# A change to a kernel

A Trainium2 kernel in raw Bass. Each change is traced through the code before it is run; then its result is given, and at the end why.

## The inputs

From the reference program:

~~~python
D_MODEL = 1024
BATCH = 1
SEQ = 512
DEPTH = 2
N_EVEN = (DEPTH + 1) // 2
N_ODD = DEPTH // 2
D_FF = 2816
RMS_EPS = 1e-6
ROPE_THETA = 10000.0
GLA_HEADS = 4
GLA_DK = 64
GLA_DV = 128
GLA_GATE_RANK = 16
GLA_GATE_TAU = 16.0
GLA_CHUNK = 64
POOL_WINDOWS = (2, 4, 8, 16)
POOL_GROUPS = 4
POOL_GROUP_DIM = 128
POOL_DIM = POOL_GROUPS * POOL_GROUP_DIM
ATT_HEADS = 8
ATT_KV_HEADS = 2
ATT_HEAD_DIM = 128
IDX_HEADS = 4
IDX_DIM = 64
TOPK_MAX = 256
Q_BLOCK = 128
EVEN_SIZES = (GLA_HEADS * GLA_DK, GLA_HEADS * GLA_DK, GLA_HEADS * GLA_DV, GLA_HEADS * GLA_DV, GLA_GATE_RANK, POOL_DIM)
EVEN_IN = sum(EVEN_SIZES)
EVEN_SPLITS = tuple(int(s) for s in np.cumsum(EVEN_SIZES)[:-1])
EVEN_MIX = GLA_HEADS * GLA_DV + POOL_DIM
ODD_SIZES = (ATT_HEADS * ATT_HEAD_DIM, ATT_KV_HEADS * ATT_HEAD_DIM, ATT_KV_HEADS * ATT_HEAD_DIM, IDX_HEADS * IDX_DIM, IDX_DIM, IDX_HEADS)
ODD_IN = sum(ODD_SIZES)
ODD_SPLITS = tuple(int(s) for s in np.cumsum(ODD_SIZES)[:-1])
CHUNK = 64
def setup_inputs(seed=0):
    out = dict(first_inputs(seed))
    for name, value in second_inputs(seed + 1).items():
        if name != "x":
            out[name + "_2"] = value
    return out
def setup_inputs(seed=0):
    import zlib
    import numpy as np
    out = dict(_drawn_inputs(seed))
    spreads = {}
    factors = {'ffn1_norm': 3.213,
     'ffn2_norm': 4.175,
     'gla_out_norm': 14.901,
     'pool_scale': 10.645,
     'final_norm': 2.782,
     'ada_b_2': 3.18,
     'a_norm_w_2': 3.113,
     'b_qn_w_2': 8.0,
     'b_kn_w_2': 8.0}
    for name, (base, spread) in spreads.items():
        noise = np.random.default_rng([zlib.crc32(name.encode()), seed]).standard_normal(out[name].shape)
        drawn = base * np.exp(spread * noise) if base else spread * noise
        out[name] = __import__('jax').numpy.asarray(drawn.astype(out[name].dtype))
    for name, factor in factors.items():
        out[name] = (out[name] * factor).astype(out[name].dtype)
    return out
~~~

## The kernel

This version passes the check below. Parts that the changes do not touch are left out, as marked.

~~~python
from contextlib import ExitStack
import concourse.bass as bass
from concourse import mybir
ALU = mybir.AluOpType
ACT = mybir.ActivationFunctionType
AX = mybir.AxisListType
F32 = mybir.dt.float32
F32R = mybir.dt.float32r
I32 = mybir.dt.int32
P = 128
T = 512
D = 1024
KT = D // P
TT = T // P
FF = 2816
FT = FF // P
# ... lines 17 to 19 left out
ROPE_THETA = 10000.0
# ... lines 21 to 25 left out
POOL_GROUPS = 4
# ... lines 27 to 31 left out
FOX_HEADS, FOX_DH = 16, 64
INV_BLOCK = 16
INV_PART = 64
RAW, SPLIT, BANKS = 4, 4, 4
AHEAD = 3
# ... lines 37 to 47 left out
BASE, _b, _t = {}, 0, 0
for _n, _nb, _nt in STAGES:
    BASE[_n] = (_b, _t)
# ... lines 51 to 55 left out
        first = BASE[f"ffn{f}"][0] + AHEAD
# ... lines 57 to 60 left out
R_FFN1, R_MIX, R_FFN2, R_FINAL, R_NORM2, R_FINAL2 = 0, 16, 32, 48, 56, 72
R_GLAN, R_POOLS, R_GATEB, R_GDNN, R_C, R_QN, R_KN, R_INV128, R_INV64 = 80, 84, 88, 90, 91, 99, 100, 101, 102
R_CONV, R_ADAB = P, 2 * P
class Steps:
    def __init__(self, sem, names, lead=0):
        self.sem, self.names, self.n, self.lead = sem, list(names), len(names), lead
# ... lines 67 to 73 left out
    def after(self, name, turn=0):
# ... lines 75 to 79 left out
def first_and_second_block(nc, a, out):
    with ExitStack() as ctx:
        def sem(name):
            return ctx.enter_context(nc.semaphore(name))
# ... lines 84 to 88 left out
        hres = sb("hres", KT * T)
        x_hi, x_lo = sb("x_hi", KT * T, F32R), sb("x_lo", KT * T, F32R)
# ... lines 91 to 111 left out
        ident, ones, ones64 = sb("ident", P), sb("ones", P), sb("ones64", P)
        swap128, swap64 = sb("swap128", P), sb("swap64", P)
        not_above, in_block, off_block = sb("not_above", P), sb("in_block", P), sb("off_block", P)
        par = sb("par", 3 * P)
        ada_hi = nc.alloc_sbuf_tensor_at("ada_hi", [P, T], F32, offset=cursor[0])
        chunk_T = sb("chunk_T", P)
        gate_w = sb("gate_w", 256, parts=16)
# ... lines 119 to 122 left out
        pool_w = sb("pool_w", POOL_GROUPS * P)
        small = sb("small", 80)
        eps_c, half_pi, nfox_b, dt_b, neg_a, eps2_c, eps_q = (small[:, k:k + 1] for k in range(7))
# ... lines 126 to 131 left out
        stage_rows = [tile(f"stage_rows{k}", 16 + k) for k in range(3)]
        x_in = tile("x_in", 0, 8)
        causal = tile("causal", 20)[:, 0:P]
        bank = [ctx.enter_context(nc.psum_tensor(f"bank{k}", [P, T], F32)) for k in range(8)]
        w_loaded = [sem(f"w_loaded{s}") for s in range(RAW)]
        part_loaded = sem("part_loaded")
        w_hi_done = sem("w_hi_done")
# ... lines 139 to 148 stand in the diff
        mean_done, std_done, rs_done = sem("mean_done"), sem("std_done"), sem("rs_done")
        diag_done, rstd_in_bank, rstd_done = sem("diag_done"), sem("rstd_in_bank"), sem("rstd_done")
        final_in_bank = sem("final_in_bank")
        xn_done, x_hi_done, x_ready = sem("xn_done"), sem("x_hi_done"), sem("x_ready")
# ... lines 153 to 162 left out
        def load_raw(sp, raw, src, i=0, n=0, cols=(0, P), kts=KT):
            sp.wait_ge(w_lo_done, raw + 1 + i * n)
            dst = w_raw[raw % RAW].rearrange("p (k c) -> p k c", c=P)[:, 0:kts, cols[0]:cols[1]]
            sp.dma_start(dst, src).then_inc(w_loaded[raw % RAW], 16)
        def load(sp, b, src, i=0, n=0, cols=(0, P), kts=KT):
            load_raw(sp, raw_of(b), src, i, n, cols, kts)
        def load_parts(sp, b, before, parts):
            raw = raw_of(b)
            sp.wait_ge(w_lo_done, raw + 1)
            for k, (src, (c0, c1)) in enumerate(parts):
                dst = w_raw[raw % RAW].rearrange("p (k c) -> p k c", c=P)[:, :, c0:c1]
                if k < len(parts) - 1:
                    sp.dma_start(dst, src).then_inc(part_loaded, 16)
                    sp.wait_ge(part_loaded, 16 * (before + k + 1))
                else:
                    sp.dma_start(dst, src).then_inc(w_loaded[raw % RAW], 16)
        def loaded(raw, i=0, n=0):
            return w_loaded[raw % RAW], 16 * (raw // RAW + 1) + i * (16 * n // RAW)
        def split_hi(act, b, i=0, n=0, raws=None):
            raw = raw_of(b)
            act.wait_ge(*loaded(raw, i, n if raws is None else raws))
            act.wait_ge(block_done, b + 1 + i * n)
            act.activation(w_hi[b % SPLIT][:], w_raw[raw % RAW][:], ACT.Copy).then_inc(w_hi_done, 1)
        def split_lo(dve, b, i=0, n=0):
            dve.wait_ge(w_hi_done, b + 1 + i * n)
            s = b % SPLIT
            dve.tensor_tensor(w_lo[s][:], w_raw[raw_of(b) % RAW][:], w_hi[s][:].bitcast(F32), ALU.subtract).then_inc(w_lo_done, 1)
        def products(pe, b, out, rhs_hi, rhs_lo, kts, first, last, i=0, n=0, part=None, parts=2, raws=None):
            if not part:
                pe.wait_ge(w_lo_done, RAW + raw_of(b) + 1 + i * (n if raws is None else raws))
            s = b % SPLIT
            for kk, kt in enumerate(kts):
                if part is not None and kk // (KT // parts) != part:
                    continue
                w = slice(kk * P, kk * P + P)
                for m, (lhs, rhs) in enumerate(((w_hi[s], rhs_hi), (w_hi[s], rhs_lo), (w_lo[s], rhs_hi))):
                    mm = pe.matmul(out, lhs[:, w], rhs(kt), start=first and kk == 0 and m == 0,
                                   stop=last and kk == len(kts) - 1 and m == 2)
            if part is None or part == parts - 1:
                mm.then_inc(block_done, 1)
        def x_of(buf):
            return lambda kt: buf[:, kt * T:kt * T + T]
        def weight_cols(w, i, k0=0, k1=KT):
            return w.rearrange("(k p) n -> p k n", p=P)[:, k0:k1, i]
        def in_turns(eng, count, body):
# ... lines 208 to 214 left out
            for u in range(4 * turns, count):
                body(u, 0, 0)
        def project_sp(sp, w, b0, count, col0):
# ... lines 218 to 233 stand in the diff
                    for u in range(4):
                        one(u, i, 4)
                for u in range(count // 4 * 4, count):
                    one(u, 0, 0)
        def first_product(pe, run, b0, t0):
            pe.wait_ge(tile_free, t0 + 1)
            for k in range(KT):
                pe.wait_ge(x_ready, KT * run + k + 1)
                products(pe, b0, bank[t0 % BANKS][:], x_of(x_hi), x_of(x_lo), range(KT), True, True, part=k, parts=KT)
        def project_dve(dve, b0, t0, count, take):
            def one(u, i, n):
                split_lo(dve, b0 + u + AHEAD, i, n)
                dve.wait_ge(block_done, SPLIT + b0 + u + 1 + i * n)
                take(u + i * n, bank[(t0 + u) % BANKS][:]).then_inc(tile_free, 1)
# ... lines 248 to 250 left out
        def down_sp(sp, w, b0, kts):
            parts = cuts(kts)
# ... lines 253 to 265 left out
        def down_pe(pe, b0, t0, kts, hi, lo, h_sem, h_count):
            parts = cuts(kts)
# ... lines 268 to 275 left out
        def down_dve(dve, b0, t0, kts, scale, after=None):
            n = len(cuts(kts))
            for q in range(KT):
# ... lines 279 to 285 left out
                dve.scalar_tensor_tensor(r, bank[(t0 + q) % BANKS][:], s, r, ALU.mult, ALU.add).then_inc(tile_free, 1)
# ... lines 287 to 289 left out
        def square_act(act, r, k, ready, count0):
            act.wait_ge(ready, count0 + k)
            if k == 0:
                if r == W_NORM:
                    act.wait_ge(sw_made, 1)
                if r:
                    act.wait_ge(mean_done, r)
                act.wait_ge(*ada_idle(r))
            if k >= 3:
                act.wait_ge(sum_added, (KT - 2) * r + k - 2)
                if r == W_NORM:
                    act.wait_ge(sum_added_w, k - 2)
            x = hres[:, k * T:k * T + T]
            act.activation((sq[k % 2] if k else sumsq)[:], x, ACT.Square).then_inc(squared, 1)
            if r == W_NORM:
                act.activation((sq_w[k % 2] if k else sumsq_w)[:], x, ACT.Square, scale=sw[:, k:k + 1]).then_inc(squared_w, 1)
        def ada_idle(r):
            return ada_added, 1 + 3 * 4 * ADA_TURNS * (2 if r >= W_NORM else 1 if r >= 4 else 0)
        def sums_pool(pool, r):
            for k in range(1, KT - 1):
                pool.wait_ge(squared, KT * r + k + 1)
                if k > 1:
                    pool.wait_ge(sum_added, (KT - 2) * r + k - 1)
                pool.tensor_tensor(sumsq[:], sumsq[:], sq[k % 2][:], ALU.add).then_inc(sum_added, 1)
                if r == W_NORM:
                    pool.wait_ge(squared_w, k + 1)
                    if k > 1:
                        pool.wait_ge(sum_added_w, k - 1)
                    pool.tensor_tensor(sumsq_w[:], sumsq_w[:], sq_w[k % 2][:], ALU.add).then_inc(sum_added_w, 1)
        def mean_pe(pe, r):
# ... lines 320 to 322 left out
            if r == W_NORM:
                pe.wait_ge(sum_added_w, KT - 2)
                for t in range(TT):
                    pe.matmul(bank[4][:, TT + t:TT + t + 1], sumsq_w[:, t * P:t * P + P], ones[:, 0:1], start=False, stop=False, skip_group_check=True)
            pe.wait_ge(squared, KT * (r + 1))
            for t in range(TT):
                mm = pe.matmul(bank[4][:, t:t + 1], sq[1][:, t * P:t * P + P], ones[:, 0:1], start=False, stop=True, skip_group_check=True)
            if r == W_NORM:
                pe.wait_ge(squared_w, KT)
# ... lines 332 to 339 stand in the diff
                std = act.activation(std4[:, TT:2 * TT], bank[4][:, TT:2 * TT], ACT.Sqrt, bias=eps2_c, scale=1.0 / D)
            std.then_inc(std_done, 1)
        def rs_dve(dve, r):
# ... lines 343 to 359 left out
        def spread_pe(pe, r):
            if r == W_NORM:
                pe.wait_ge(diag_done, spreads(r) - 1)
                pe.matmul(bank[4][:], ones[:], diag[0][:], start=True, stop=True).then_inc(rstd_in_bank, 1)
                pe.wait_ge(diag_done, spreads(r))
                pe.matmul(bank[6][:], ones[:], diag[1][:], start=True, stop=True).then_inc(final_in_bank, 1)
            else:
                pe.wait_ge(diag_done, spreads(r))
                pe.matmul(bank[4][:], ones[:], diag[0][:], start=True, stop=True).then_inc(rstd_in_bank, 1)
        def fold_hi(act, gain, k, ready, count0):
            act.wait_ge(ready, count0 + k)
            x = slice(k * T, k * T + T)
            act.activation(x_hi[:, x], hres[:, x], ACT.Copy, scale=gain[:, k:k + 1]).then_inc(x_hi_done, 1)
# ... lines 373 to 377 left out
        def fold_dve(dve, gain, run, ready, count0):
            def after(k):
                dve.wait_ge(ready, count0 + k)
                dve.wait_ge(x_hi_done, KT * run + k + 1)
                x = slice(k * T, k * T + T)
                dve.scalar_tensor_tensor(x_lo[:, x], hres[:, x], gain[:, k:k + 1], x_hi[:, x].bitcast(F32),
                                         ALU.mult, ALU.subtract).then_inc(x_ready, 1)
            return after
        def weights_act(act):
            act.wait_ge(sw_squared, 1)
            act.activation(sw[:], sw[:], ACT.Sqrt, bias=eps_c).then_inc(sw_made, 1)
# ... lines 389 to 395 left out
        def norm_act(act, r, run, shift):
            std_act(act, r)
            for k in range(KT):
                act.wait_ge(xn_done, KT * (run - FOLDED) + k + 1)
                act.activation(x_hi[:, k * T:k * T + T], xn[k % 2][:], ACT.Identity, bias=shift[:, k:k + 1]).then_inc(x_hi_done, 1)
        def norm_dve(dve, r, run, gain, shift):
            spread_dve(dve, r)
            dve.wait_ge(rstd_in_bank, r + 1)
            def low(k):
                dve.wait_ge(x_hi_done, KT * run + k + 1)
                hi = x_hi[:, k * T:k * T + T].bitcast(F32)
                dve.scalar_tensor_tensor(x_lo[:, k * T:k * T + T], xn[k % 2][:], shift[:, k:k + 1], hi,
                                         ALU.add, ALU.subtract).then_inc(x_ready, 1)
            for k in range(KT):
                if k >= 2:
                    low(k - 2)
                    dve.wait_ge(x_ready, KT * run + k - 1)
# ... lines 413 to 415 left out
            low(KT - 1)
        def final_norm_dve(dve):
            dve.wait_ge(final_in_bank, 1)
            for k in range(KT):
                x = hres[:, k * T:k * T + T]
                dve.scalar_tensor_tensor(x, x, par[:, R_FINAL + k:R_FINAL + k + 1], bank[6][:], ALU.mult, ALU.mult).then_inc(normed, 1)
# ... lines 422 to 434 stand in the diff
                with sp.Fori(0, turns) as i:
                    for u in range(4):
                        own(AHEAD + u, i, 4, 8)
                        load_raw(sp, raw_of(b0 + AHEAD + u) + 1, weight_cols(a["ada_w_2"][m], bass.ds(i * (4 * P) + u * P, P)), i, 8)
            o0 = AHEAD + 4 * turns
            with sp.Fori(0, (2 * FT - o0) // 4) as i:
                for u in range(4):
                    own(o0 + u, i, 4, 4)
            for o in range(o0 + (2 * FT - o0) // 4 * 4, 2 * FT):
                own(o)
            down_sp(sp, wo, b0 + 2 * FT, FT)
# ... lines 446 to 470 left out
        def ada_column(pe, f, u, i=0, turns=0):
# ... lines 472 to 474 left out
            pe.matmul(bank[5][:, bass.ds(i * 4 + (4 * turns + u), 1)], ada_sum[u % 4][:], ones[:, 0:1], start=True, stop=True).then_inc(ada_summed, 1)
        def ada_dve(dve, f):
# ... lines 477 to 479 left out
            dve.tensor_tensor(mod[:, n * m:n * m + n], bank[5][:, 0:n], par[:, R_ADAB + n * m:R_ADAB + n * m + n], ALU.add).then_inc(mod_done, 1)
            dve.wait_ge(mod_done, m + 1)
            s = 3 * KT * m + KT
            dve.scalar_tensor_tensor(gain2[:, m * KT:m * KT + KT], mod[:, s:s + KT], 1.0,
                                     par[:, R_NORM2 + m * KT:R_NORM2 + m * KT + KT], ALU.add, ALU.mult).then_inc(gain_done, 1)
            if m == 0:
                dve.wait_ge(gain_done, 1)
# ... lines 487 to 496 stand in the diff
                        ada_column(pe, f, *column)
                    pe.wait_ge(tile_free, t0 + o + 1 + i * 4)
                    products(pe, b0 + o, bank[(t0 + o) % BANKS][:], x_of(x_hi), x_of(x_lo), range(KT), True, True, i, 4, raws=raws)
                first_product(pe, run, b0, t0)
                mean_pe(pe, r)
                one(1)
                spread_pe(pe, r)
                one(2)
                one(3)
                with pe.Fori(0, ADA_TURNS - 1) as i:
                    for u in range(4):
                        one(4 + u, i, raws=8, column=(u, i))
                for u in range(4):
                    one(4 * ADA_TURNS + u, column=(u, 0, ADA_TURNS - 1))
                with pe.Fori(0, FT // 2 - ADA_TURNS - 1) as i:
                    for u in range(4):
                        one(4 * ADA_TURNS + 4 + u, i)
            down_pe(pe, b0 + 2 * FT, t0 + 2 * FT, FT, h_hi, h_lo, h_ready, FT * f + FT)
# ... lines 515 to 521 left out
        def ffn_act(act, f, r, after):
            b0, t0 = BASE[f"ffn{f}"]
            folded_act(act, r)
            def turn(o0, raws, turn0, i, ada):
                for s in range(2):
                    pair = FT * f + 2 * turn0 + s + 1
                    split_hi(act, b0 + o0 + 2 * s + AHEAD, i, 4, raws)
                    act.wait_ge(tile_free, BANKS + t0 + o0 + 2 * s + 1 + i * 4)
                    act.activation(gate_s[s][:], gate_s[s][:], ACT.Silu).then_inc(silu_done, 1)
                    split_hi(act, b0 + o0 + 2 * s + 1 + AHEAD, i, 4, raws)
                    act.wait_ge(prod_done, pair + i * 2)
# ... lines 533 to 541 stand in the diff
                    o = o0 + 2 * s
                    split_lo(dve, b0 + o + AHEAD, i, 4)
                    if ada:
                        ada_multiply(dve, f, 2 * s, i)
                    dve.wait_ge(block_done, SPLIT + b0 + o + 1 + i * 4)
                    dve.tensor_tensor(gate_s[s][:], bank[(t0 + o) % BANKS][:], rstd[:], ALU.mult).then_inc(tile_free, 1)
                    split_lo(dve, b0 + o + 1 + AHEAD, i, 4)
                    if ada:
                        ada_multiply(dve, f, 2 * s + 1, i)
                    dve.wait_ge(block_done, SPLIT + b0 + o + 2 + i * 4)
                    dve.tensor_tensor(prod[s][:], bank[(t0 + o + 1) % BANKS][:], rstd[:], ALU.mult).then_inc(tile_free, 1)
                    dve.wait_ge(silu_done, pair + i * 2)
                    dve.wait_ge(tile_free, BANKS + t0 + o + 2 + i * 4)
                    dve.tensor_tensor(prod[s][:], prod[s][:], gate_s[s][:], ALU.mult).then_inc(prod_done, 1)
                    dve.wait_ge(h_hi_done, pair + i * 2)
                    h = col(i * 2 + 2 * turn0 + s)
                    dve.tensor_tensor(h_lo[:, h], prod[s][:], h_hi[:, h].bitcast(F32), ALU.subtract).then_inc(h_ready, 1)
            ffn_turns(dve, f, turn)
            if ada_of(f):
                ada_dve(dve, f)
            down_dve(dve, b0 + 2 * FT, t0 + 2 * FT, FT, 0.5, after)
# ... lines 563 to 568 left out
        class Gla:
# ... lines 570 to 598 left out
            pool = Steps(sem("gla_pool"), ["ones", "reset"] + [n for g in (3, 2, 1, 0) for n in gla_windows(g)])
# ... lines 600 to 618 left out
        def gla_pe(pe, run, r):
# ... lines 620 to 663 left out
            def squares_summed(h):
                pe.wait_ge(*G.act.after(f"sq{h}"))
                pe.wait_ge(*(G.act.after(f"ln{h - 2}") if h >= 2 else G.dve.after(f"add1{(6, 5)[h]}")))
                pe.matmul(bank[6 + h % 2][:], ones[:], G.o_sq[h % 2][:], start=True, stop=True).then_inc(*s.done(f"sum{h}"))
            def pooled(g):
                pe.wait_ge(*G.act.after(f"ln{5 - g}" if g >= 2 else f"oc{3 - g}"))
                pe.wait_ge(*G.pool.after(f"less{g}"))
                pe.matmul(gla_pooled(g)[:], pool_w[:, g * P:g * P + P], G.u[g][:], start=True, stop=True).then_inc(*s.done(f"pw{g}"))
# ... lines 672 to 677 left out
            pe.wait_ge(params_loaded, 16 * PARAM_LOADS)
            pe.wait_ge(*gla_taken("a"))
            for m in range(2):
                pe.matmul(bank[4 + m][:], gate_w[:, m * P:m * P + P], G.a_lr[0:16, :], start=True, stop=True).then_inc(*s.done(f"z{m}"))
# ... lines 682 to 720 left out
            def part(q, kts, first, last):
# ... lines 722 to 743 left out
        def gla_act(act, r, after):
# ... lines 745 to 789 left out
            def squares(*heads):
# ... lines 791 to 795 left out
                for h in heads:
                    act.activation(G.o_n[h][:], bank[4 + h % 2][:], ACT.Copy, scale=par[:, R_GLAN + h:R_GLAN + h + 1]).then_inc(*s.done(f"oc{h}"))
            def logarithms(*heads):
                for h in heads:
                    act.wait_ge(*G.pe.after(f"sum{h}"))
                    act.activation(G.o_rs[h][:], bank[6 + h % 2][:], ACT.Ln, bias=eps_c, scale=1.0 / P).then_inc(*s.done(f"ln{h}"))
# ... lines 802 to 824 left out
        def gla_dve(dve, r, after):
# ... lines 826 to 909 left out
            def low(h):
                dve.wait_ge(*G.act.after(f"hi{h}"))
                x = slice(h * T, h * T + T)
                dve.tensor_tensor(h_lo[:, x], G.out(h)[:], h_hi[:, x].bitcast(F32), ALU.subtract).then_inc(*s.done(f"lo{h}"))
# ... lines 914 to 929 left out
        def gla_pool(pool):
# ... lines 931 to 935 left out
            for g in (3, 2, 1, 0):
                pool.wait_ge(*gla_taken(f"u{g}"))
                src = G.u[g]
                for d in range(g + 1):
# ... lines 940 to 943 left out
                    src = dst
# ... lines 945 to 957 left out
        class Dsa:
            b0, t0 = BASE["dsa"]
            kk, wi, qi = tile("dsa_kk", 8), tile("dsa_wi", 9), [tile(f"dsa_qi{m}", 10 + m) for m in range(2)]
# ... lines 961 to 966 left out
            part = [tile(f"dsa_part{m}", (47, 46)[m]) for m in range(2)]
            part2 = [tile(f"dsa_part2{m}", (45, 21)[m]) for m in range(2)]
            straight = [tile(f"dsa_straight{m}", (47, 44)[m]) for m in range(2)]
            turned = [tile(f"dsa_turned{m}", (13, 15)[m]) for m in range(2)]
# ... lines 971 to 1034 left out
        def dsa_pe(pe, run, r):
# ... lines 1036 to 1090 left out
            def turned(u):
                keys = dsa_unit(u)[3]
                pe.wait_ge(*H.pool.after(f"pn{u}"))
                pe.wait_ge(*(H.act.after(f"pc{u - 2}") if u >= 2 else S.act.after(f"sw_{S.late[u - 2]}")))
                for k in range(keys // P):
                    mm = pe.transpose(bank[4 + u % 2][:, k * P:k * P + P], S.p[u % 4][:, k * P:k * P + P], ident[:])
                mm.then_inc(*H.pe.done(f"pt{u}"))
# ... lines 1098 to 1182 left out
        def dsa_dve(dve, r, after):
# ... lines 1184 to 1271 left out
            def low(n):
                t, _, g, _ = dsa_unit(n * DSA_GROUP)
                dve.wait_ge(*H.act.after(f"hi{n}"))
                dve.tensor_tensor(by_heads(h_lo, t, g), heads3(dsa_out(n)), by_heads(h_hi, t, g).bitcast(F32), ALU.subtract).then_inc(*H.dve.done(f"lo{n}"))
# ... lines 1276 to 1314 left out
        class Gdn:
# ... lines 1316 to 1322 left out
            C, inv, tmp = (gdn_blocks[:, k * P:k * P + P].rearrange("p (c i) -> p c i", i=INV_BLOCK) for k in range(3))
# ... lines 1324 to 1401 left out
        def first(h):
            return bank[(4, 7)[h]]
# ... lines 1404 to 1411 left out
        def gdn_sp(sp):
            G, w, wo, b0 = Gdn, a["a_w_in_2"][0], a["a_w_out_2"][0], Gdn.b0
# ... lines 1414 to 1452 left out
        def gdn_pe(pe, run):
# ... lines 1454 to 1470 left out
            def turned(out, x, step):
                for t in range(TT):
                    c = slice(t * P, t * P + P)
                    mm = pe.transpose(out[:, c], x[:, c], ident[:])
                mm.then_inc(*H.pe.done(step))
# ... lines 1476 to 1615 left out
        GDN_CONV = ("q", "k", "v0", "v1")
        def gdn_act(act, after):
# ... lines 1618 to 1707 left out
            def turn(j, p, i, at):
                pe, dve, pool, own = ((lambda n, S=S: act.wait_ge(*S.after(n, j))) for S in (H.pe, H.dve, H.pool, H.act))
                odd, more = 1 - gdn_odd(at), at.kind != "last"
                def run(step, out, src, f, **kw):
# ... lines 1712 to 1801 left out
        def gdn_dve(dve):
# ... lines 1803 to 1807 left out
            dve.scalar_tensor_tensor(G.x[r, :], G.x[r, :], 0.0, G.ax[r, :], ALU.max, ALU.add).then_inc(*s.done("sp"))
# ... lines 1809 to 1816 left out
            def conv(u, j, i, at, odd):
                dve.wait_ge(*at.through(GDN_CONV[u], i))
                dve.wait_ge(*N.act.after(f"cw{u}", j))
                c, src = gdn_conv(u, odd), at.bank(GDN_CONV[u])
                for d, n in ((1, "a"), (2, "b"), (3, None)):
                    if d > 1:
                        dve.wait_ge(*N.dve.after(f"c{'ab'[d - 2]}{u}", j))
                    ins = dve.scalar_tensor_tensor(c[:, d:T], src[:, 0:T - d], par[:, gdn_tap(3 - d, u, j)], c[:, d:T], ALU.mult, ALU.add)
# ... lines 1825 to 1846 left out
            for g in range(4):
                one = [P, 4, P // INV_BLOCK, INV_BLOCK]
                made = dve.tensor_copy(G.pick[g][:, :].rearrange("p (k b c) -> p k b c", k=4, c=INV_BLOCK),
# ... lines 1850 to 1865 left out
            def low(p):
                for h in range(2):
                    dve.wait_ge(*GdnOut.act.after(f"hi_{h}", p))
                    dve.tensor_tensor(G.o_lo[h][:], G.sq[h][:], G.o_hi[h][:].bitcast(F32), ALU.subtract).then_inc(*GdnOut.dve.done(f"lo_{h}"))
            def turn(j, p, i, at):
# ... lines 1871 to 1902 left out
                for k in range(GDN_STEPS):
                    rows = (second(1), second(0), first(0), first(1))[k // 4][:, (k % 4) * P:(k % 4) * P + P].rearrange("p (c i) -> p c i", i=INV_BLOCK)
# ... lines 1905 to 2102 left out
        def fox_next_pe(pe, n, j, m, i):
            F, N = Fox, FoxNext
            k, part = divmod(n, 4)
# ... lines 2106 to 2108 left out
            if n in (7, 10):
                k = (7, 10).index(n)
                pe.wait_ge(*N.act.after(f"sq_{'qk'[k]}", j))
                pe.matmul(fox_bank(m, k)[:], ones64[:], F.sq[k][:], start=True, stop=True).then_inc(*N.pe.done(f"sum_{'qk'[k]}"))
# ... lines 2113 to 2117 left out
        def fox_next_act(act, n, j, m, i, scored):
# ... lines 2119 to 2125 left out
            if n in (8, 11):
# ... lines 2127 to 2129 left out
                act.activation(F.sd[k][:], fox_bank(m, k)[:], ACT.Ln, bias=eps_c, scale=1.0 / FOX_DH).then_inc(*N.act.done(f"ln_{'qk'[k]}"))
# ... lines 2131 to 2150 left out
        def fox_next_dve(dve, n, j, m, i, scored):
# ... lines 2152 to 2155 left out
            def normed(k, x, row):
                n = "qk"[k]
                dve.wait_ge(*N.act.after(f"rs_{n}", j))
                dve.scalar_tensor_tensor(x[:], x[:], par[:, row:row + 1], F.sd[k][:], ALU.mult, ALU.mult).then_inc(*N.dve.done(f"n_{n}"))
# ... lines 2160 to 2189 left out
        def fox_next_pool(pool, j):
            F, N = Fox, FoxNext
            for h in range(2):
                r = fox_rows(h)[0]
                pool.wait_ge(*N.act.after(f"k2_{h}", j))
                pool.tensor_tensor(F.k3[h][r, :], F.k2[h][r, :].bitcast(F32), ones[r, 0:1].to_broadcast([64, T]), ALU.mult).then_inc(*N.pool.done(f"k3_{h}"))
        def fox_pe(pe, run):
# ... lines 2197 to 2200 left out
            def turn(j, i, m, last):
# ... lines 2202 to 2212 left out
                def turned(u):
                    h, b = divmod(u, TT)
                    if b == 0:
                        pe.wait_ge(*H.pool.after(f"pn{u + 3}", j))
                    pe.wait_ge(*(H.act.after(f"pc{u - 2}", j) if u >= 2 else H.act.after(f"ex{u + 6}", j)))
                    for t in range(b, TT):
                        mm = pe.transpose(bank[4 + u % 2][:, (t - b) * P:(t - b + 1) * P], fox_p(TT * h + t)[:, b * P:b * P + P], ident[:])
                    mm.then_inc(*H.pe.done(f"t{u}"))
# ... lines 2221 to 2260 left out
        def fox_act(act, after):
            F, N, H, s = Fox, FoxNext, FoxTurn, Fox.act
            act.sem_inc(H.act.sem, H.act.lead)
            project_act(act, F.b0, 1)
            act.wait_ge(tile_free, BANKS + F.t0 + 1)
            r = slice(0, P)
            act.activation(F.x[r, :], F.f[r, :], ACT.Identity, bias=nfox_b[r, :]).then_inc(*s.done("x"))
            act.activation(F.ax[r, :], F.f[r, :], ACT.Abs, bias=nfox_b[r, :]).then_inc(*s.done("ax"))
# ... lines 2269 to 2273 left out
            for n in range(16):
                if n == 8:
                    act.wait_ge(*F.dve.after("ones"))
# ... lines 2277 to 2301 left out
        def fox_dve(dve, after):
# ... lines 2303 to 2305 left out
            def forget():
# ... lines 2307 to 2309 left out
                dve.wait_ge(*F.pool.after("ones"))
# ... lines 2311 to 2317 left out
                for q in (32, 96):
                    low = dve.tensor_tensor(F.c_parts[q:q + 32, :], F.cum[q:q + 32, :], F.hi48[q:q + 32, :].bitcast(F32), ALU.subtract)
                low.then_inc(*s.done("parts"))
# ... lines 2321 to 2323 left out
                fill.then_inc(*s.done("ones"))
                dve.wait_ge(*s.after("ones"))
            dve.sem_inc(H.dve.sem, 1)
# ... lines 2327 to 2356 left out
        def fox_pool(pool):
            F, H = Fox, FoxTurn
            pool.wait_ge(tile_free, resid("gdn") + KT - 1)
            pool.memset(F.all_ones[:], 1.0).then_inc(*F.pool.done("ones"))
# ... lines 2361 to 2367 left out
            fox_turns(pool, turn)
        ROWS = [("ffn1_norm", R_FFN1), ("mix_norm", R_MIX), ("ffn2_norm", R_FFN2), ("final_norm", R_FINAL),
                ("norm_w_2", R_NORM2), ("final_norm_w_2", R_FINAL2), ("gla_out_norm", R_GLAN), ("pool_scale", R_POOLS),
# ... lines 2371 to 2413 stand in the diff
            def step(ins):
                made[0] += 1
                ins.then_inc(consts_made, 1)
                pool.wait_ge(consts_made, made[0])
            def keep(t, pattern, base, cm, op, fill):
                step(pool.affine_select(out=t, in_=t, pattern=pattern, compare_op=op, fill=fill, base=base, channel_multiplier=cm))
            for k in range(2):
# ... lines 2421 to 2433 stand in the diff
            keep(swap128[:], line, 64, 1, ALU.not_equal, 1.0)
            for b in range(4):
                keep(swap64[:, 32 * b:32 * b + 32], [[-1, 32]], (32 if b % 2 else -32) - 32 * b, 1, ALU.not_equal, 1.0 if b % 2 else -1.0)
            right = [[1, P]]
            keep(not_above[:], right, 0, -1, ALU.is_ge, NEG)
            keep(causal, line, 0, 1, ALU.is_ge, NEG)
# ... lines 2440 to 2448 left out
            step(pool.memset(chunk_T[:], 1.0))
            keep(chunk_T[:], [[1, P]], 0, -1, ALU.is_ge, 0.0)
            step(pool.memset(chunk_T[0:64, 64:P], 0.0))
            for g in range(POOL_GROUPS):
                w = 2 ** (g + 1)
                step(pool.memset(inv_count[:, 16 * g:16 * g + 16], 1.0 / w))
# ... lines 2455 to 2476 stand in the diff
            dve.sem_inc(ada_added, 1)
            dve.sem_inc(ada_summed, 4)
            dve.wait_ge(rows_zeroed, 1)
            dve.memset(eps_c, EPS)
# ... lines 2481 to 2502 stand in the diff
            dve.tensor_reduce(own_block[:], ident[:, :].rearrange("p (g b i) -> p b g i", g=P // INV_PART, i=INV_BLOCK), AX.XY, ALU.add)
            dve.tensor_copy(causal_r[:], causal)
        y_T, y = tile("y_T", 8, KT), tile("y", 30, KT)
        OUT_BANKS = (5, 7, 0, 2, 6, 1, 3, 5)
        def end_sp(sp):
            for b in range(BLOCKS, BLOCKS + AHEAD):
                load(sp, b, weight_cols(a["b_w_out_2"][0], slice(0, P)))
            for t in range(TT):
                for h in range(2):
                    sp.wait_ge(out_taken[h], t + 1)
                    x = slice(h * T, h * T + T)
                    sp.dma_start(out[0, t * P:t * P + P, x], y[:, t * D + h * T:t * D + h * T + T]).then_inc(out_stored, 16)
            sp.wait_ge(out_stored, 2 * 16 * TT)
# ... lines 2516 to 2521 stand in the diff
                square_act(act, r, k, tile_free, resid("fox"))
            return after
        def end_rows(eng, r, h, copy):
# ... lines 2525 to 2546 left out
        def resid(name):
            b0, t0 = BASE[name]
            nt = dict((n, t) for n, _, t in STAGES)[name]
            return BANKS + t0 + nt - KT + 1
        def gain(r):
            return par[:, r:r + KT]
# ... lines 2553 to 2559 stand in the diff
            dsa_sp(sp)
            ffn_sp(sp, 3, a["ffn2_wi"][1], a["ffn2_wo"][1])
            gdn_sp(sp)
# ... lines 2563 to 2584 left out
        def _(act):
            def fold(gain, r, name):
                return fold_act(act, gain, r, tile_free, resid(name))
# ... lines 2588 to 2590 left out
            ffn_act(act, 1, 2, fold(gain(R_FFN1 + KT), 3, "ffn1"))
            ffn_act(act, 2, 3, fold(gain(R_MIX + KT), 4, "ffn2"))
            weights_act(act)
            dsa_act(act, 4, fold(gain(R_FFN2 + KT), 5, "dsa"))
            ffn_act(act, 3, 5, squares_act(act, 6, "ffn3"))
            norm_act(act, 6, 6, mod[:, 0:KT])
# ... lines 2597 to 2611 stand in the diff
            dsa_dve(dve, 4, fold(gain(R_FFN2 + KT), 5, "dsa"))
            ffn_dve(dve, 3, 5, None)
            norm_dve(dve, 6, 6, gain2[:, 2 * KT:3 * KT], mod[:, 0:KT])
            gdn_dve(dve)
            norm_dve(dve, 7, 7, gain2[:, KT:2 * KT], mod[:, 3 * KT:4 * KT])
            fox_dve(dve, None)
            end_dve(dve, 8)
# ... lines 2619 to 2626 stand in the diff
            dsa_pe(pe, 4, 4)
            ffn_pe(pe, 3, 5, 5)
            mean_pe(pe, 6)
            spread_pe(pe, 6)
# ... lines 2631 to 2639 left out
def kernel(**inputs):
# ... lines 2641 to 2646 left out
    for name in _INS:
        v = _np.ascontiguousarray(inputs[name])
        arrays[f"in_{name}_dram"] = v
        args[name] = nc.dram_tensor(f"in_{name}_dram", v.shape, _mybir.dt.from_np(v.dtype), kind="ExternalInput").ap()
    inv = _np.concatenate([_np.float32(ROPE_THETA) ** (-_np.arange(0, d, 2, dtype=_np.float32) / _np.float32(d))
                           for d in (ATT_DH, IDX_DIM, IDX_DIM)]).astype(_np.float32)[None, :]
    arrays["in_inv_dram"] = inv
    args["inv"] = nc.dram_tensor("in_inv_dram", inv.shape, _mybir.dt.float32, kind="ExternalInput").ap()
# ... lines 2655 to 2658 left out
~~~

## The check

Each version is built for the chip and then run in the instruction-level simulator with its race detector on. The run must end, and the outputs must be finite and agree with the reference within bounds. A version can fail by a data race, a semaphore race, a deadlock, NaN or inf, wrong values, a read of memory that it has not written, or a refusal by the build. The simulator fills memory that was never written with NaN and refuses most reads of bytes that still belong to an earlier tile. The race detector takes semaphore waits and drains, with what follows from them, as order. Queue order serves between TensorE's matmuls and transposes, except in the row-tile case below; on another engine it does not order a compute instruction's write after an earlier compute instruction's read, whatever the distance. It also counts as data races, when nothing orders them, two engines on one PSUM bank and 32-partition quadrant, reads included; two matmuls from different row tiles of one tiling mode into one bank and quadrant; and two Pool instructions in which different Q7 cores both read or both write the same 16 partitions, the cores being counted from each operand's start partition. A wait on an engine's compute instruction covers its earlier compute instructions. Most reads of SBUF or PSUM bytes last written under another tensor's name are refused, padding included.

## Change 1, to the kernel above

~~~diff
--- before.py
+++ after.py
@@ -139,10 +139,10 @@
         w_lo_done = sem("w_lo_done")
         block_done = sem("block_done")
         tile_free = sem("tile_free")
-        x_loaded, x_turned, x_taken = sem("x_loaded"), sem("x_turned"), sem("x_taken")
+        x_loaded, x_turned, x_taken = [sem(f"x_loaded{h}") for h in range(2)], sem("x_turned"), sem("x_taken")
         rows_loaded, params_loaded, rows_zeroed = sem("rows_loaded"), sem("params_loaded"), sem("rows_zeroed")
         rows_turned, rows_taken = sem("rows_turned"), sem("rows_taken")
-        consts_made, ident_made = sem("consts_made"), sem("ident_made")
+        consts_made, gain_loaded = sem("consts_made"), sem("gain_loaded")
         eps_made, cond_made = sem("eps_made"), sem("cond_made")
         squared, sum_added = sem("squared"), sem("sum_added")
         squared_w, sum_added_w, sw_made, sw_squared = sem("squared_w"), sem("sum_added_w"), sem("sw_made"), sem("sw_squared")
@@ -218,16 +218,18 @@
             in_turns(sp, count, lambda u, i, n: load(sp, b0 + u, weight_cols(w, bass.ds(col0 + u * P + i * (n * P), P)), i, n))
         def project_act(act, b0, count):
             in_turns(act, count, lambda u, i, n: split_hi(act, b0 + u + AHEAD, i, n))
-        def project_pe(pe, run, b0, t0, count, r=None):
+        def project_pe(pe, run, b0, t0, count, r=None, begun=0):
             def one(u, i, n):
                 pe.wait_ge(tile_free, t0 + u + 1 + i * n)
                 products(pe, b0 + u, bank[(t0 + u) % BANKS][:], x_of(x_hi), x_of(x_lo), range(KT), True, True, i, n)
-            first_product(pe, run, b0, t0)
+            if not begun:
+                first_product(pe, run, b0, t0)
+                begun = 1
             if r is not None:
                 mean_pe(pe, r)
-            for u in range(1, min(count, 4)):
+            for u in range(begun, min(count, 4)):
                 one(u, 0, 0)
-                if u == 1 and r is not None:
+                if u == begun and r is not None:
                     spread_pe(pe, r)
             if count > 4:
                 with pe.Fori(1, count // 4) as i:
@@ -332,8 +334,9 @@
                 for t in range(TT):
                     mm = pe.matmul(bank[4][:, TT + t:TT + t + 1], sq_w[1][:, t * P:t * P + P], ones[:, 0:1], start=False, stop=True, skip_group_check=True)
             mm.then_inc(mean_done, 1)
-        def std_act(act, r):
-            act.activation(small[:, 72 + r % 8:73 + r % 8], eps_c, ACT.Sqrt)
+        def std_act(act, r, warm=True):
+            if warm:
+                act.activation(small[:, 72 + r % 8:73 + r % 8], eps_c, ACT.Sqrt)
             act.wait_ge(mean_done, r + 1)
             std = act.activation(std4[:, 0:TT], bank[4][:, 0:TT], ACT.Sqrt, bias=eps_c, scale=1.0 / D)
             if r == W_NORM:
@@ -422,13 +425,15 @@
         FOLDED = 6
         def ada_of(f):
             return f in ADA_FFNS
-        def ffn_sp(sp, f, wi, wo):
+        def ffn_sp(sp, f, wi, wo, behind=None):
             b0, _ = BASE[f"ffn{f}"]
             def own(o, i=0, n=0, raws=0):
                 src = weight_cols(wi, bass.ds(i * (n // 2 * P) + o // 2 * P + o % 2 * FF, P))
                 load_raw(sp, raw_of(b0 + o), src, i, raws)
             for o in range(AHEAD):
                 own(o)
+                if behind:
+                    behind(o)
             turns = ADA_TURNS if ada_of(f) else 0
             if turns:
                 m = ADA_FFNS.index(f)
@@ -487,10 +492,10 @@
                 dve.tensor_tensor(gain2[:, 2 * KT:3 * KT], gain2[:, 0:KT], par[:, R_FINAL:R_FINAL + KT], ALU.mult).then_inc(gain_done, 1)
                 dve.tensor_tensor(sw[:], par[:, R_FINAL:R_FINAL + KT], par[:, R_FINAL:R_FINAL + KT], ALU.mult).then_inc(sw_squared, 1)
                 dve.wait_ge(gain_done, 2)
-        def ffn_pe(pe, f, run, r):
+        def ffn_pe(pe, f, run, r, begun=0):
             b0, t0 = BASE[f"ffn{f}"]
             if not ada_of(f):
-                project_pe(pe, run, b0, t0, 2 * FT, r)
+                project_pe(pe, run, b0, t0, 2 * FT, r, begun)
             else:
                 def one(o, i=0, turns=0, raws=4, column=None):
                     if column is not None:
@@ -533,9 +538,11 @@
                     act.activation(h_hi[:, col(i * 2 + 2 * turn0 + s)], prod[s][:], ACT.Copy).then_inc(h_hi_done, 1)
             ffn_turns(act, f, turn)
             down_act(act, b0 + 2 * FT, FT, after)
-        def ffn_dve(dve, f, r, after):
+        def ffn_dve(dve, f, r, after, first=None):
             b0, t0 = BASE[f"ffn{f}"]
             folded_dve(dve, r)
+            if first:
+                first(dve)
             def turn(o0, raws, turn0, i, ada):
                 for s in range(2):
                     pair = FT * f + 2 * turn0 + s + 1
@@ -2371,43 +2378,51 @@
                 ("gla_gate_b", R_GATEB), ("a_norm_w_2", R_GDNN), ("c_2", R_C)]
         ROW_LOADS, PARAM_LOADS = len(ROWS) + 2 * 4 + 2, 8
         def start_sp(sp):
+            load_x(sp, 0)
+        def load_x(sp, h):
             for t in range(TT):
-                sp.dma_start(x_in[:, t * D:t * D + D], a["x"][0, t * P:t * P + P, :]).then_inc(x_loaded, 16)
-        def start_act(act):
-            def rows(src):
-                src = src.flatten()
-                return src.rearrange("(r c) -> r c", c=P)
-            act.wait_ge(rows_zeroed, 1)
-            for name, r in ROWS:
+                x = slice(h * D // 2, (h + 1) * D // 2)
+                sp.dma_start(x_in[:, t * D + x.start:t * D + x.stop], a["x"][0, t * P:t * P + P, x]).then_inc(x_loaded[h], 16)
+        def rows(src):
+            src = src.flatten()
+            return src.rearrange("(r c) -> r c", c=P)
+        def start_rows(sp):
+            for name, r in ROWS[1:]:
                 src = rows(a[name])
-                act.dma_start(stage_rows[0][r:r + src.shape[0], 0:P], src).then_inc(rows_loaded, 16)
+                sp.dma_start(stage_rows[0][r:r + src.shape[0], 0:P], src).then_inc(rows_loaded, 16)
             for name, r in (("b_qn_w_2", R_QN), ("b_kn_w_2", R_KN)):
                 for half in range(2):
-                    act.dma_start(stage_rows[0][r:r + 1, half * 64:half * 64 + 64], a[name]).then_inc(rows_loaded, 16)
+                    sp.dma_start(stage_rows[0][r:r + 1, half * 64:half * 64 + 64], a[name]).then_inc(rows_loaded, 16)
             for half in range(2):
-                act.dma_start(stage_rows[0][R_INV128:R_INV128 + 1, half * 64:half * 64 + 64], a["inv"][:, 0:64]).then_inc(rows_loaded, 16)
-            act.dma_start(stage_rows[0][R_INV64:R_INV64 + 1, 0:64], a["inv"][:, 64:128]).then_inc(rows_loaded, 16)
-            act.dma_start(stage_rows[0][R_INV64:R_INV64 + 1, 64:128], a["inv"][:, 64:128]).then_inc(rows_loaded, 16)
-            act.dma_start(stage_rows[1][:, 0:P], rows(a["a_conv_w_2"])).then_inc(rows_loaded, 16)
-            act.dma_start(stage_rows[2][0:2 * 3 * KT, 0:P], rows(a["ada_b_2"])).then_inc(rows_loaded, 16)
-            act.dma_start(gate_w[:], a["gla_gate_w"][0]).then_inc(params_loaded, 16)
-            act.dma_start(pool_w[:, :].rearrange("c (g d) -> c g d", g=POOL_GROUPS),
+                sp.dma_start(stage_rows[0][R_INV128:R_INV128 + 1, half * 64:half * 64 + 64], a["inv"][:, 0:64]).then_inc(rows_loaded, 16)
+            sp.dma_start(stage_rows[0][R_INV64:R_INV64 + 1, 0:64], a["inv"][:, 64:128]).then_inc(rows_loaded, 16)
+            sp.dma_start(stage_rows[0][R_INV64:R_INV64 + 1, 64:128], a["inv"][:, 64:128]).then_inc(rows_loaded, 16)
+            sp.dma_start(stage_rows[1][:, 0:P], rows(a["a_conv_w_2"])).then_inc(rows_loaded, 16)
+            sp.dma_start(stage_rows[2][0:2 * 3 * KT, 0:P], rows(a["ada_b_2"])).then_inc(rows_loaded, 16)
+            sp.dma_start(gate_w[:], a["gla_gate_w"][0]).then_inc(params_loaded, 16)
+            sp.dma_start(pool_w[:, :].rearrange("c (g d) -> c g d", g=POOL_GROUPS),
                           a["pool_w"][0].rearrange("g c d -> c g d")).then_inc(params_loaded, 16)
             for r in (0, 32, 64, 96):
-                act.dma_start(nfox_b[r:r + FOX_HEADS, :], a["b_f_bias_2"].rearrange("o h -> h o")).then_inc(params_loaded, 16)
-            act.dma_start(dt_b[32:48, :], a["a_dt_bias_2"].rearrange("o h -> h o")).then_inc(params_loaded, 16)
-            act.dma_start(neg_a[32:48, :], a["a_A_log_2"].rearrange("o h -> h o")).then_inc(params_loaded, 16)
-            split_hi(act, 0)
+                sp.dma_start(nfox_b[r:r + FOX_HEADS, :], a["b_f_bias_2"].rearrange("o h -> h o")).then_inc(params_loaded, 16)
+            sp.dma_start(dt_b[32:48, :], a["a_dt_bias_2"].rearrange("o h -> h o")).then_inc(params_loaded, 16)
+            sp.dma_start(neg_a[32:48, :], a["a_A_log_2"].rearrange("o h -> h o")).then_inc(params_loaded, 16)
+        def start_act(act):
+            name, r = ROWS[0]
+            src = rows(a[name])
+            act.wait_ge(rows_zeroed, 1)
+            act.dma_start(stage_rows[0][r:r + src.shape[0], 0:P], src).then_inc(gain_loaded, 16)
             act.wait_ge(rows_taken, 1)
             for k in range(KT):
                 fold_hi(act, gain(R_FFN1), k, x_taken, 1)
-            for b in range(1, AHEAD):
+                if k < 2:
+                    split_hi(act, k)
+                square_act(act, 0, k, x_taken, 1)
+            for b in range(2, AHEAD):
                 split_hi(act, b)
-            for k in range(KT):
-                square_act(act, 0, k, x_taken, 1)
-            act.wait_ge(eps_made, 1)
+            act.wait_ge(rows_taken, 2)
             act.activation(cond[:], par[:, R_C:R_C + KT], ACT.Silu).then_inc(cond_made, 1)
             act.wait_ge(params_loaded, 16 * PARAM_LOADS)
+            act.wait_ge(eps_made, 1)
         consts_total = []
         def start_pool(pool):
             made = [0]
@@ -2421,13 +2436,16 @@
                 step(pool.memset(stage_rows[2 * k][:, 0:P], 0.0))
             step(pool.memset(small[:], 0.0))
             pool.sem_inc(rows_zeroed, 1)
+            step(pool.memset(ident[:], 0.0))
+            line = [[-1, P]]
+            keep(ident[:], line, 0, 1, ALU.not_equal, 1.0)
+            step(pool.memset(ones[:], 1.0))
+            consts_total.append(made[0])
+            sums_pool(pool, 0)
             step(pool.memset(causal, 0.0))
-            for t, v in ((ident, 0.0), (ones, 1.0), (ones64, 0.0), (swap128, 0.0), (swap64, 0.0), (not_above, 0.0),
+            for t, v in ((ones64, 0.0), (swap128, 0.0), (swap64, 0.0), (not_above, 0.0),
                          (in_block, 1.0), (off_block, 1.0)):
                 step(pool.memset(t[:], v))
-            line = [[-1, P]]
-            keep(ident[:], line, 0, 1, ALU.not_equal, 1.0)
-            pool.sem_inc(ident_made, 1)
             for r in (slice(0, 64), slice(64, P)):
                 step(pool.memset(ones64[r, r], 1.0))
             keep(swap128[:], line, -64, 1, ALU.not_equal, -1.0)
@@ -2455,22 +2473,35 @@
                 for t in range(w - 1):
                     step(pool.memset(inv_count[:, 16 * g + t:16 * g + t + 1], 1.0 / (t + 1)))
             consts_total.append(made[0])
-            sums_pool(pool, 0)
         def start_pe(pe):
             pe.sem_inc(block_done, SPLIT)
-            pe.wait_ge(ident_made, 1)
-            pe.wait_ge(x_loaded, 16 * TT)
-            for k in range(KT):
+            pe.wait_ge(consts_made, consts_total[0])
+            def turned(k):
+                if k % (KT // 2) == 0:
+                    pe.wait_ge(x_loaded[k // (KT // 2)], 16 * TT)
                 if k >= 2:
                     pe.wait_ge(x_taken, k - 1)
                 for t in range(TT):
                     mm = pe.transpose(bank[5 + k % 2][:, t * P:t * P + P], x_in[:, t * D + k * P:t * D + k * P + P], ident[:])
                 mm.then_inc(x_turned, 1)
-                if k == 2:
-                    pe.wait_ge(rows_loaded, 16 * ROW_LOADS)
-                    for n in range(3):
-                        mm = pe.transpose(bank[7][:, n * P:n * P + P], stage_rows[n][:, 0:P], ident[:])
-                    mm.then_inc(rows_turned, 1)
+            pe.wait_ge(gain_loaded, 16)
+            pe.transpose(bank[7][:, 0:2 * KT], stage_rows[0][R_FFN1:R_FFN1 + 2 * KT, 0:P], ident[0:2 * KT, 0:2 * KT]).then_inc(rows_turned, 1)
+            turned(0)
+            turned(1)
+            b0, t0 = BASE["ffn0"]
+            for k in range(KT):
+                if k + 2 < KT:
+                    turned(k + 2)
+                pe.wait_ge(x_ready, k + 1)
+                for u in range(2):
+                    if k == 0:
+                        pe.wait_ge(tile_free, t0 + u + 1)
+                    products(pe, b0 + u, bank[(t0 + u) % BANKS][:], x_of(x_hi), x_of(x_lo), range(KT), True, True, part=k, parts=KT)
+            pe.wait_ge(rows_loaded, 16 * (ROW_LOADS - 1))
+            pe.wait_ge(rows_taken, 1)
+            for n in range(3):
+                mm = pe.transpose(bank[7][:, n * P:n * P + P], stage_rows[n][:, 0:P], ident[:])
+            mm.then_inc(rows_turned, 1)
         def start_dve(dve):
             dve.sem_inc(w_lo_done, RAW)
             dve.sem_inc(tile_free, BANKS)
@@ -2481,22 +2512,25 @@
             dve.memset(eps2_c, EPS * EPS)
             dve.memset(eps_q, EPS * GDN_DH)
             dve.memset(half_pi, TWO_PI / 4).then_inc(eps_made, 1)
-            for k in range(KT):
-                dve.wait_ge(x_turned, k + 1)
-                dve.tensor_copy(hres[:, k * T:k * T + T], bank[5 + k % 2][:]).then_inc(x_taken, 1)
-                if k == 2:
-                    dve.wait_ge(rows_turned, 1)
-                    dve.tensor_copy(par[:], bank[7][:, 0:3 * P]).then_inc(rows_taken, 1)
-            dve.wait_ge(rows_taken, 1)
-            split_lo(dve, 0)
+            dve.wait_ge(consts_made, consts_total[0])
+            dve.wait_ge(rows_turned, 1)
+            dve.tensor_copy(par[:, 0:2 * KT], bank[7][:, 0:2 * KT]).then_inc(rows_taken, 1)
             low = fold_dve(dve, gain(R_FFN1), 0, x_taken, 1)
-            for k in range(KT):
-                low(k)
-            for b in range(1, AHEAD):
+            for k in range(KT + 1):
+                if k < KT:
+                    dve.wait_ge(x_turned, k + 1)
+                    dve.tensor_copy(hres[:, k * T:k * T + T], bank[5 + k % 2][:]).then_inc(x_taken, 1)
+                if k:
+                    low(k - 1)
+                    if k <= 2:
+                        split_lo(dve, k - 1)
+            for b in range(2, AHEAD):
                 split_lo(dve, b)
+            dve.wait_ge(rows_turned, 2)
+            dve.tensor_copy(par[:, 2 * KT:3 * P], bank[7][:, 2 * KT:3 * P]).then_inc(rows_taken, 1)
             dve.wait_ge(cond_made, 1)
         def constants_dve(dve):
-            dve.wait_ge(consts_made, consts_total[0])
+            dve.wait_ge(consts_made, consts_total[1])
             dve.tensor_copy(ident_r[:], ident[:])
             dve.tensor_copy(ones_r[:], ones[:])
             dve.tensor_reduce(eye16[:], ident[:, :].rearrange("p (b i) -> p i b", i=INV_BLOCK), AX.X, ALU.add)
@@ -2516,6 +2550,8 @@
         def end_act(act, r):
             gain = par[:, R_FINAL2:R_FINAL2 + KT]
             def after(k):
+                if k == KT - 1:
+                    act.activation(small[:, 72 + r % 8:73 + r % 8], eps_c, ACT.Sqrt)
                 act.wait_ge(tile_free, resid("fox") + k)
                 x = slice(k * T, k * T + T)
                 act.activation(y_T[:, x], hres[:, x], ACT.Copy, scale=gain[:, k:k + 1]).then_inc(out_normed, 1)
@@ -2553,7 +2589,12 @@
         @block.sync
         def _(sp):
             start_sp(sp)
-            ffn_sp(sp, 0, a["ffn1_wi"][0], a["ffn1_wo"][0])
+            def behind(o):
+                if o == 0:
+                    load_x(sp, 1)
+                if o == AHEAD - 1:
+                    start_rows(sp)
+            ffn_sp(sp, 0, a["ffn1_wi"][0], a["ffn1_wo"][0], behind)
             gla_sp(sp)
             ffn_sp(sp, 1, a["ffn2_wi"][0], a["ffn2_wo"][0])
             ffn_sp(sp, 2, a["ffn1_wi"][1], a["ffn1_wo"][1])
@@ -2597,15 +2638,14 @@
             gdn_act(act, squares_act(act, 7, "gdn"))
             norm_act(act, 7, 7, mod[:, 3 * KT:4 * KT])
             fox_act(act, end_act(act, 8))
-            std_act(act, 8)
+            std_act(act, 8, False)
             end_rows(act, 8, 1, lambda out, x, s: act.activation(out, x, ACT.Copy, scale=s))
         @block.vector
         def _(dve):
             def fold(gain, run, name):
                 return fold_dve(dve, gain, run, tile_free, resid(name))
             start_dve(dve)
-            constants_dve(dve)
-            ffn_dve(dve, 0, 0, fold(gain(R_MIX), 1, "ffn0"))
+            ffn_dve(dve, 0, 0, fold(gain(R_MIX), 1, "ffn0"), constants_dve)
             gla_dve(dve, 1, fold(gain(R_FFN2), 2, "gla"))
             ffn_dve(dve, 1, 2, fold(gain(R_FFN1 + KT), 3, "ffn1"))
             ffn_dve(dve, 2, 3, fold(gain(R_MIX + KT), 4, "ffn2"))
@@ -2619,8 +2659,8 @@
         @block.tensor
         def _(pe):
             start_pe(pe)
-            pe.wait_ge(consts_made, consts_total[0])
-            ffn_pe(pe, 0, 0, 0)
+            ffn_pe(pe, 0, 0, 0, 2)
+            pe.wait_ge(consts_made, consts_total[1])
             gla_pe(pe, 1, 1)
             ffn_pe(pe, 1, 2, 2)
             ffn_pe(pe, 2, 3, 3)
~~~

### Trace

**Step 1. Inventory of the hunks.**
- Semaphores: `x_loaded` becomes two, `ident_made` goes, `gain_loaded` arrives.
- `project_pe`: `begun` skips products already issued; `spread_pe` follows `one(begun)`.
- `std_act`: optional table warm-up into `small`.
- `ffn_sp`: callback `behind(o)` after each of the first three weight loads.
- `ffn_pe` and `ffn_dve`: pass `begun` and run `first` (now `constants_dve`).
- Start, DMA side: x in two halves; `start_rows` moves all row and parameter loads but the first from ACT to SP. They write `stage_rows[0..2]`, `gate_w`, `pool_w`, `small`.
- `start_act`: only the gain row stays, then folds, splits and squares interleave.
- `start_pool`: ident and ones come first, `sums_pool(pool, 0)` next, other constants last; two totals.
- `start_pe` and `start_dve`: a small transpose into bank 7, two products interleaved with banks 5 and 6, then the full row transposes.
- End: the warm-up moves to k == 7. Block bodies are rewired.

**Step 2. `begun`.** With `begun=2`, `first_product` is skipped, `mean_pe` runs, then u = 2 with `spread_pe` after it, then u = 3. Units 0 and 1 were issued in `start_pe`, each with `block_done` incremented at part 7 by `if part is None or part == parts - 1`. Part 0 waits `w_lo_done >= RAW + raw_of(b) + 1`; `if not part` is true for 0. The other callers keep 0, and that gives the old order.

**Step 3. Does the interleaved start deadlock?** PE: gain transpose, turned(0), turned(1), then for k = 0 turned(2), which needs `x_taken >= 1`. DVE copies chunk 0, then chunk 1, then `low(0)`, which needs `x_hi_done >= 1`. ACT gives that once `x_taken >= 1`. `split_lo(0)` needs `w_hi_done >= 1`, issued by ACT right after fold 0. PE's k = 0 product of unit 1 needs `w_lo_done >= 6`, from `split_lo(1)` at DVE k = 2, after copy 2 (turned(2) already issued) and after ACT's `split_hi(1)`. ACT must first pass `square_act(0)`, which waits `ada_added >= 1`, given by `dve.sem_inc(ada_added, 1)`. A middle trip, k = 3: PE issues turned(5), needing `x_taken >= 4`; DVE's fourth copy needs `x_turned >= 4`, issued at k = 1. ACT's square 3 waits `sum_added >= 1`, which Pool gives after square 1, since `sums_pool` now precedes the long constants. At k = 8 DVE only runs `low(7)`. The chain advances.

**Step 4. Bank 7 and par.** The first transpose takes 16 partitions in and gives [128, 16] out, with `ident[0:16, 0:16]`; the shapes agree. DVE copies columns 0 to 15 and increments `rows_taken` to 1. PE waits `rows_taken >= 1` before the three full transposes into bank 7, and `rows_turned` reaches 2 before the second copy. ACT reads `R_C` after `rows_taken >= 2`. That region closes. Banks 5 and 6 alternate behind `x_turned` and `x_taken`, with products in banks 0 and 1, so no engine pair shares a bank unordered there.

**Step 5. Row counts.** `ROW_LOADS` counts every row load; one went to `gain_loaded`, hence `16 * (ROW_LOADS - 1)`. The other loads are len(ROWS) − 1 + 4 + 4 + 2, the same number. `x_loaded[h]` is waited at 64 for 4 loads each, all of them. No partial count is used.

**Step 6. Who orders the moved loads after Pool's zeroing?** Pool runs `step(pool.memset(stage_rows[2 * k][:, 0:P], 0.0))` for k = 0 and 1, and `step(pool.memset(small[:], 0.0))`, then `pool.sem_inc(rows_zeroed, 1)`. Before, `act.wait_ge(rows_zeroed, 1)` stood ahead of every row load. Now that wait is only in `start_act`, before the gain row. On SP the run is:
- `load_x(sp, 0)`: four DMAs, no wait.
- `own(0)`: waits `w_lo_done >= raw + 1`, so 1.
- `load_x(sp, 1)`: no wait.
- - `own(1)`, `own(2)`: waits of 2 and 3, raw numbers 1 and 2.
- `start_rows(sp)`: first DMA `stage_rows[0][r:...]`, no wait at all.

Could the `w_lo_done` wait carry the zeroing? DVE issues `dve.sem_inc(w_lo_done, RAW)` first in `start_dve`, giving 4 at once, and only later `dve.wait_ge(rows_zeroed, 1)`. So values 1 to 3 are met with no dependence on Pool. The gain load on ACT has the wait, but SP waits for nothing from ACT.

Thus the memset of `stage_rows[0]` (all rows) and SP's row loads write the same bytes, ordered by nothing. The same holds for `stage_rows[2]` against the `ada_b_2` load, and for `small` against the loads of `nfox_b`, `dt_b` and `neg_a`. Different engines and queues share no order. This is a write-after-write race.

**Step 7. Other new neighbours.** `eps_c` and the other DVE memsets in `small` still follow `rows_zeroed`. `gate_w`, `pool_w` and `stage_rows[1]` show no printed memset against them. The `R_GDNN` and other later rows are read by PE after `rows_loaded`, which orders the DMAs but not the memset against them; PE's wait on `consts_made` orders only PE after the memset.

**Step 8. Late constants.** `constants_dve` waits `consts_total[1]`, and PE waits the same before `gla_pe`. Tile 20 (`causal`) is now zeroed during ffn0; whether ffn0 uses that tile is in left-out lines and stays open. The end warm-up writes column 72 and reads `eps_c`, long since made.

**Step 9. Weighing.** Timing would probably let the memsets finish first, so the values may well be right, but between these Pool memsets and SP loads the detector accepts only semaphore or drain order. The missing `rows_zeroed` wait on SP holds on every schedule and comes at the very start. A deadlock is excluded by step 3. The forecast is a data race on `stage_rows[0]`, with `small` and `stage_rows[2]` alike.

Verdict before the run: it fails with a data race (chance of passing: 5 in 100).

### Result

The version failed with a data race.

~~~text
RaceCondition: Single-core race (core 0)
WRITE(stage_rows0_110) without proper synchronization with prior op WRITE(stage_rows0_110) which is Pool instruction #5, but this WRITE is only synchronized with Pool instructions through #4. The current op is SDMA packets on HWDGE queue of SP (qSPDynamicHW) engines 0,1,2,3,4,5,6,7,8,9,10,11,12,13,14,15 (#11 on engine 0).
Prior Instruction I-1660 :  PL Memset out=[dt.float32@stage_rows0_110_set:[[512, 128], [1, 128]]] mode=Const constant=0  update:S[consts_made]++1
Current Instruction I-286 :  SP DMACopy out=[dt.float32@stage_rows0_110_set+8192:[[512, 16], [1, 128]]] in=[dt.float32@in_mix_norm_dram_set:[[128, 16], [1, 128]]] queue=qSPDynamicHW mode=Copy oob_is_err=True cce_op=AluOpType.bypass single_packet=False ant_dge_precooked=True  update:S[rows_loaded]+=16
~~~

## Trying a fix

Step 6 found this: the SP load of `mix_norm`, 16 rows at offset 8192, into `stage_rows[0]` is ordered through Pool #4, while the 128-row memset is #5. SP needs `rows_zeroed` once, ahead of all loads in `start_rows`, which also covers `stage_rows[2]` and `small`.

~~~diff
--- before.py
+++ after.py
@@ -2388,4 +2388,5 @@
             return src.rearrange("(r c) -> r c", c=P)
         def start_rows(sp):
+            sp.wait_ge(rows_zeroed, 1)
             for name, r in ROWS[1:]:
                 src = rows(a[name])
~~~

Pool raises `rows_zeroed` only after `step` has waited for the memsets of `stage_rows[0]`, `stage_rows[2]` and `small`, so every moved load now follows them. The count is raised once and Pool waits for nobody before it, so no deadlock arises. The remaining risk is a second fault hidden so far: the left-out placement of `sq`, or `causal` in tile 20, now written during ffn0. The printed orders look closed, so a pass is likely. Chance of passing: 85 in 100.

The patched version passed the check.

The pass confirms that the missing wait was the fault and that no second fault shows in the checker; the patched version was not run on a chip. The patch cures the fault: one wait at the head of `start_rows` orders all the moved loads. It keeps the whole change. It gives up only SP's freedom to issue the row and parameter loads, and the weight loads behind them, before Pool's zeroing ends. No other printed place needs mending.

## Why change 1 failed

A completion on one engine orders a write on another queue only through a wait there. This comes from the check's own rules and from the Trainium skill's big-picture page, which calls unsynchronised access to the same memory a real hazard.

Before the change, `act.wait_ge(rows_zeroed, 1)` stood ahead of every row and parameter load on ACT. The move left it behind. On a chip a memset that came after a load would wipe the loaded rows; neither version was run on one.

The trace in hindsight. Step 6 decided it, by finding SP's waits of 1, 2 and 3 met at once by the 4 that DVE gives. Its further pairs, `stage_rows[2]` and `small`, are not in the message; the patched version puts both behind the same wait. The passing run also supports step 3's absence of deadlock. Step 8 left the use of tile 20 during ffn0 open, because those lines are left out; the pass shows no fault there for the checker.

To carry over. When loads move from one engine's queue to another, list every wait that stood ahead of them on the old queue. For each order that the loads still need, above all behind a memset of the same buffer, find on the new queue the same wait or another from which that order follows.
